# A change to a kernel

A Trainium2 kernel in Tile for eight cores. Each change is traced through the code before it is run; then its result is given, and at the end why.

## The inputs

From the reference program:

~~~python
D_MODEL = 1024
BATCH = 1
SEQ = 512
DEPTH = 2
S5_WIDTH = D_MODEL // 2
S5_GROUP = 16
S5_GROUPS = S5_WIDTH // S5_GROUP
S5_STATE = 64
FOX_HEAD_DIM = 64
FOX_HEADS = (D_MODEL - S5_WIDTH) // FOX_HEAD_DIM
FOX_WIDTH = FOX_HEADS * FOX_HEAD_DIM
Q_BLOCK = 128
EVEN_IN = S5_WIDTH + 3 * FOX_WIDTH + FOX_HEADS
EVEN_MIX = S5_WIDTH + FOX_WIDTH
POOL_WIDTH = D_MODEL // 2
POOL_WINDOWS = (2, 4, 8, 16)
POOL_GROUPS = len(POOL_WINDOWS)
POOL_GROUP_DIM = POOL_WIDTH // POOL_GROUPS
SGU_WIDTH = D_MODEL // 2
SGU_GROUPS = 4
SGU_GROUP_DIM = SGU_WIDTH // SGU_GROUPS
CHUNK = 128
ODD_IN = POOL_WIDTH + 2 * SGU_WIDTH
ODD_MIX = POOL_WIDTH + SGU_WIDTH
D_FF = 4 * D_MODEL
N_EVEN = (DEPTH + 1) // 2
N_ODD = DEPTH // 2
EPS = 1e-6
kernel_name = 'hybrid_s5_fox_pool_sgu'
_first_inputs = setup_float32
_narrow_inputs = setup_float32
~~~

The reference program's inputs, by name, type and shape, before any split over the cores:

~~~text
x: bfloat16 [1, 512, 1024]
mix_pre_g: bfloat16 [2, 1024]
mix_post_g: bfloat16 [2, 1024]
mlp_pre_g: bfloat16 [2, 1024]
mlp_post_g: bfloat16 [2, 1024]
w_in_even: bfloat16 [1, 1024, 2056]
s5_lam_re: bfloat16 [1, 32, 64]
s5_lam_im: bfloat16 [1, 32, 64]
s5_log_dt: bfloat16 [1, 32]
s5_b_re: bfloat16 [1, 32, 64, 16]
s5_b_im: bfloat16 [1, 32, 64, 16]
s5_c_re: bfloat16 [1, 32, 16, 64]
s5_c_im: bfloat16 [1, 32, 16, 64]
s5_d: bfloat16 [1, 512]
s5_w_glu: bfloat16 [1, 512, 512]
fox_b_f: bfloat16 [1, 8]
w_out_even: bfloat16 [1, 1024, 1024]
w_in_odd: bfloat16 [1, 1024, 1536]
pool_w: bfloat16 [1, 4, 128, 128]
pool_scale: bfloat16 [1, 512]
sgu_ln_g: bfloat16 [1, 512]
sgu_ln_b: bfloat16 [1, 512]
sgu_w_s: bfloat16 [1, 4, 128, 128]
sgu_b_s: bfloat16 [1, 4, 128]
w_out_odd: bfloat16 [1, 1024, 1024]
mlp_w1: bfloat16 [2, 1024, 4096]
mlp_w2: bfloat16 [2, 4096, 1024]
~~~

## The kernel

This version passes the check below.

~~~python
import math
import ml_dtypes
import numpy as np
from concourse import bass, mybir
from concourse.libnrt import PhysicalAddress, get_dma_mask_from_physical, logical_to_physical_core_id
ACT = mybir.ActivationFunctionType
ALU = mybir.AluOpType
BF = mybir.dt.bfloat16
F32 = mybir.dt.float32
AX = ("core_a", "core_b", "hbm")
GROUPS = [list(range(8))]
EPS = 1e-6
MAGIC = 12582912.0
TWO_PI = 6.2831850
NM = 73
LN_EXP = "natural_log_exp_and_others"
WINDOWS = (2, 4, 8, 16)
def input_shard_spec():
    return {
        "x": (None, AX, None),
        "s5_lam_re": (None, AX, None),
        "s5_lam_im": (None, AX, None),
        "s5_log_dt": (None, AX),
        "s5_b_re": (None, AX, None, None),
        "s5_b_im": (None, AX, None, None),
        "s5_c_re": (None, AX, None, None),
        "s5_c_im": (None, AX, None, None),
        "s5_d": (None, AX),
        "fox_b_f": (None, AX),
        "mlp_w1": (None, None, AX),
        "mlp_w2": (None, AX, None),
    }
def _to_rank0(arm):
    base = arm.logical - arm.logical % 8
    phys = [logical_to_physical_core_id(base + r, arm.node_id_4, trn_type="TRN2") for r in range(8)]
    masks = [get_dma_mask_from_physical(p, phys[0]) for p in phys]
    return PhysicalAddress.from_phys(phys[0]), masks[arm.logical % 8], sum(m.bit_count() for m in masks)
def _bf(a):
    return np.ascontiguousarray(a.astype(ml_dtypes.bfloat16))
def _const_shared():
    p = np.arange(128)
    ident = np.eye(128, dtype=np.float32)
    tri = np.ones((128, 512), np.float32)
    tri[:, :128] = (p[:, None] <= p[None, :]).astype(np.float32)
    mask = np.where(p[None, :] <= p[:, None], 0.0, -1e30).astype(np.float32)
    return _bf(np.concatenate([ident, tri, mask], axis=1))
def _const_f32():
    t = np.zeros((128, NM + 2), np.float32)
    t[:, :9] = np.arange(9)
    t[:, 9:NM] = 8 * np.arange(64)
    g = (np.arange(128) // 16) % 2
    t[:, NM] = g == 0
    t[:, NM + 1] = g == 1
    return t
def _const_rank():
    out = np.zeros((8, 64, 256 + 256 + 128), np.float32)
    s = np.arange(64)[:, None]
    t = np.arange(64)[None, :]
    for c in range(8):
        for g, w in enumerate(WINDOWS):
            cnt = np.minimum(64 * c + t + 1, w).astype(np.float32)
            own = ((s <= t) & (t - s < w)) / cnt - (s == t)
            out[c, :, g * 64 : (g + 1) * 64] = own
            if c > 0:
                sp = np.arange(16)[:, None] - 16
                halo = (t - sp < w) / float(w)
                at = 256 + g * 64
                out[c, :16, at : at + 64] = halo
        full = np.arange(128)[None, :]
        rows = np.arange(64)[:, None] + 64 * (c % 2)
        out[c, :, 512 : 640] = full <= rows
    return _bf(out)
def kernel(tc, ins, outs):
    nc = tc.nc
    out = outs[0]
    out_rows = out[0] if len(out.shape) == 3 else out
    V, S, G, T = nc.vector, nc.scalar, nc.gpsimd, nc.tensor
    cst_d = nc.inline_tensor(_const_shared(), name="cst_shared")
    cf_d = nc.inline_tensor(_const_f32(), name="cst_f32")
    cr_d = nc.inline_tensor(_const_rank(), name="cst_rank")
    pid = nc.sync.partition_id()
    pid_t = nc.tensor.partition_id()
    pid_v = nc.vector.partition_id()
    S.preload_act_table_set(LN_EXP)
    with (
        tc.sbuf_pool(name="sb", bufs=1) as sb,
        tc.psum_pool(name="ps", bufs=1) as pp,
        tc.manual_schedule(),
    ):
        n_tile = [0]
        def tl(shape, dt=BF, name=None, tag=None, bufs=1):
            n_tile[0] += 1
            nm = name or f"t{n_tile[0]}"
            if tag is None:
                return sb.tile(shape, dt, name=nm)
            return sb.tile(shape, dt, name=nm, tag=tag, bufs=bufs)
        def x8(shape, name=None):
            return tl(shape, BF, name, tag="X8", bufs=3)
        def ps(shape=(128, 512), dt=F32, tag="A", bufs=5):
            n_tile[0] += 1
            return pp.tile(list(shape), dt, name=f"p{n_tile[0]}", tag=tag, bufs=bufs)
        def small(shape, dt=F32):
            return ps(shape, dt, tag="S", bufs=2)
        def warm(n):
            d = ps(tag="D", bufs=1)
            for _ in range(n):
                T.matmul(d[:], lhsT=zeros[:, 0:128], rhs=zeros[:], start=True, stop=True)
        def after(dma, inst):
            tc.add_manual_dep(
                dma.ins, inst.ins.name,
                mybir.DependencyInfo(mybir.DependencyClass.Sync, mybir.DependencyReason.DATA),
                reason="bulk load behind an exchange",
            )
            return dma
        ones = tl([128, 128], name="ones")
        V.memset(ones[:], 1.0 / 1024)
        zeros = tl([128, 512], name="zeros")
        V.memset(zeros[:], 0.0)
        def open_exchange(outs, n):
            block = tc.collective(replica_groups=GROUPS, shared_outs=outs, sems=n)
            return block, block.__enter__()
        def send(x, pieces, form="repeat"):
            block, cc = x
            for (dst, src_, pattern), sem in zip(pieces, cc.sems):
                inc = cc.remote_dma_broadcast_einops(dst, src_, remote_sem=sem, **{form: pattern})
                cc.wait_inc(sem, inc, acquire=[dst])
            block.__exit__(None, None, None)
        idx = tl([128, 8], name="idx")
        V.memset(idx[:], 0.0)
        V.tensor_copy(out=idx[:, 0:2], in_=zeros[:, bass.ds((pid_v // 2) * 2, 2)])
        d_ps = ps(tag="D", bufs=1)
        for at_ in ((pid_t + 7) % 8, (pid_t // 2) * 2):
            T.matmul(d_ps[0:1, 0:8], lhsT=idx[:, bass.ds(at_, 1)], rhs=idx[:], start=True, stop=True)
        hg0 = x8([128, 8, 8, 64], "hg0")
        x_h0 = open_exchange([hg0[:]], 3)
        bb_in = tl([128, 2, 2, 32], name="bb_in")
        km = tl([64, 8, 64], name="km")
        vsc = tl([128, 2, 2, 64], F32, name="vsc")
        o64 = tl([64, 128], name="o64")
        V.memset(bb_in[:], 0.0)
        V.memset(km[:], 0.0)
        V.memset(vsc[:, :, :, 0:1], 0.0)
        V.memset(o64[:], 1.0)
        xs = tl([64, 1024], name="xs")
        nc.sync.dma_start(out=xs[:], in_=ins["x"][0])
        win = ins["w_in_even"][0]
        w_uq = tl([128, 8, 128], name="w_uq")
        w_k = tl([128, 8, 64], name="w_k")
        w_v = tl([128, 8, 65], name="w_v")
        src = lambda at, n: win[:, bass.ds(pid * n + at, n)].rearrange("(k p) c -> p k c", p=128)
        nc.sync.dma_start(out=w_uq[:, :, 0:64], in_=src(0, 64))
        nc.sync.dma_start(out=w_uq[:, :, 64:128], in_=src(512, 64))
        nc.sync.dma_start(out=w_k[:], in_=src(1024, 64))
        nc.sync.dma_start(out=w_v[:, :, 0:64], in_=src(1536, 64))
        nc.sync.dma_start(out=w_v[:, :, 64:65], in_=src(2048, 1))
        cst = tl([128, 768], name="cst")
        nc.scalar.dma_start(out=cst[:, 0:128], in_=cst_d[:, 0:128])
        ident, tri, cmask = cst[:, 0:128], cst[:, 128:640], cst[:, 640:768]
        vecs = tl([76, 128], name="vecs")
        def load_vec(q, i, nm):
            n = 16 if i < 4 else 4
            at = 16 * i if i < 4 else 64 + 4 * (i - 4)
            q.dma_start(out=vecs[at : at + n, :], in_=ins[nm].rearrange("l (k p) -> (l k) p", p=128))
        load_vec(nc.scalar, 0, "mix_pre_g")
        prm = tl([128, 6], name="prm")
        ldt = ins["s5_log_dt"][0].rearrange("(a g) -> g a", a=2)
        for g in range(2):
            nc.gpsimd.dma_start(
                out=prm[64 * g : 64 * g + 64, 4:6], in_=ldt[g : g + 1, :].to_broadcast([64, 2])
            )
        nc.scalar.dma_start(out=prm[:, 0:2], in_=ins["s5_lam_re"][0].rearrange("(a g) p -> (g p) a", a=2))
        nc.scalar.dma_start(out=prm[:, 2:4], in_=ins["s5_lam_im"][0].rearrange("(a g) p -> (g p) a", a=2))
        cf = tl([128, NM + 2], F32, name="cf")
        nc.gpsimd.dma_start(out=cf[:], in_=cf_d[:, :])
        c_in = tl([64, 2, 64], name="c_in")
        for c, nm in enumerate(("s5_c_re", "s5_c_im")):
            nc.gpsimd.dma_start(out=c_in[:, c, :], in_=ins[nm][0].rearrange("g h p -> (g h) p"))
        d_in = tl([64, 1], name="d_in")
        nc.gpsimd.dma_start(out=d_in[:], in_=ins["s5_d"][0].unsqueeze(1))
        bf_in = tl([128, 1], name="bf_in")
        nc.gpsimd.dma_start(out=bf_in[:], in_=ins["fox_b_f"][0:1, :].to_broadcast([128, 1]))
        for c, nm in enumerate(("s5_b_re", "s5_b_im")):
            for g in range(2):
                nc.sync.dma_start(
                    out=bb_in[64 * g : 64 * g + 64, c, :, 16 * g : 16 * g + 16],
                    in_=ins[nm][0].rearrange("(a g) p h -> g p a h", a=2)[g],
                )
        nc.sync.dma_start(out=cst[:, 128:768], in_=cst_d[:, 128:768])
        wglu = tl([128, 8, 512], name="wglu")
        V.memset(wglu[64:128], 0.0)
        wo0 = tl([128, 8, 1024], tag="X16", bufs=1)
        wi1 = tl([128, 8, 1536], name="wi1")
        crk = tl([64, 640], name="crk")
        wpool = tl([128, 4, 128], name="wpool")
        wsgu = tl([64, 4, 128], name="wsgu")
        bsgu = tl([128, 4, 64], name="bsgu")
        wo1 = []
        w1, w2 = [], []
        def load_w1(l):
            w1.append(tl([128, 8, 512], tag="W8", bufs=4))
            return nc.sync.dma_start(out=w1[l][:], in_=ins["mlp_w1"][l].rearrange("(k p) f -> p k f", p=128))
        def load_w2(l):
            w2.append(tl([128, 4, 1024], tag="W8", bufs=4))
            return nc.sync.dma_start(out=w2[l][:], in_=ins["mlp_w2"][l].rearrange("(k p) f -> p k f", p=128))
        def load_attn_window(at):
            after(nc.sync.dma_start(out=wglu[0:64], in_=ins["s5_w_glu"][0].rearrange("(r p) c -> p r c", p=64)), at)
            for i in range(2):
                nc.sync.dma_start(
                    out=wo0[64 * i : 64 * i + 64],
                    in_=ins["w_out_even"][0, 512 * i : 512 * i + 512, :].rearrange("(r p) c -> p r c", p=64),
                )
            load_w1(0)
            load_w2(0)
            for i, nm in enumerate(("mix_post_g", "mlp_pre_g", "mlp_post_g", "pool_scale", "sgu_ln_g", "sgu_ln_b")):
                load_vec(nc.sync, 1 + i, nm)
            nc.sync.dma_start(out=crk[:], in_=cr_d[bass.ds(pid, 1), :, :].rearrange("o s f -> (o s) f"))
            pid2 = pid % 2
            nc.sync.dma_start(
                out=wsgu[:], in_=ins["sgu_w_s"][0][:, bass.ds(pid2 * 64, 64), :].rearrange("g t s -> t g s")
            )
        def load_out_window(at):
            after(load_wi1(0, 4), at)
        def load_wi1(k0, k1):
            return nc.sync.dma_start(
                out=wi1[:, k0:k1, :],
                in_=ins["w_in_odd"][0][128 * k0 : 128 * k1, :].rearrange("(k p) f -> p k f", p=128),
            )
        eps_t = tl([128, 1], F32, name="eps_t")
        V.memset(eps_t[:], EPS)
        hpi_t = tl([128, 1], F32, name="hpi_t")
        V.memset(hpi_t[:], math.pi / 2)
        ep = tl([128, 2, 8, 64], name="ep")
        hp = tl([128, 2, 9, 64], name="hp")
        warm(2)
        x_ps = ps([128, 8, 64], BF)
        for k in range(8):
            T.transpose(x_ps[:, k, :], xs[:, 128 * k : 128 * k + 128], ident[:64, :64])
        gv = tl([128, 76], F32, name="gv")
        gvec = lambda which, l: gv[:, 16 * which + 8 * l : 16 * which + 8 * l + 8]
        rows_b = lambda r, n=8: r.unsqueeze(1).to_broadcast([128, n, 64])
        chan_b = lambda g, n=8: g.unsqueeze(2).to_broadcast([128, n, 64])
        def sums(pieces, extra=()):
            ss = small([128, 64])
            sqs = []
            tot = sum(p.shape[1] for p in pieces) + len(extra)
            i = 0
            for e in extra:
                T.matmul(ss[:], lhsT=ident, rhs=e[:], start=(i == 0), stop=False)
                i += 1
            for p in pieces:
                n = p.shape[1]
                sq = tl([128, 8, 64], tag="sq", bufs=3)
                S.activation(out=sq[:, 0:n], in_=p, func=ACT.Square)
                for k in range(n):
                    T.matmul(ss[:], lhsT=ones[:], rhs=sq[:, k, :], start=(i == 0), stop=(i == tot - 1))
                    i += 1
                    sqs.append(sq[:, k, :])
            return ss, sqs
        def rsqrt(src, bias, p=128, n=64, low=None):
            sv = tl([p, n], F32, tag=f"sv{n}", bufs=2)
            if bias is None:
                S.activation(out=sv[:], in_=src, func=ACT.Ln)
            else:
                S.activation(out=sv[:], in_=src, func=ACT.Ln, bias=bias)
            if low is not None:
                S.activation(out=low, in_=sv[:], func=ACT.Exp, scale=-0.5)
            r = tl([p, n], F32, tag=f"r{n}", bufs=2)
            S.activation(out=r[:], in_=sv[:], func=ACT.Exp, scale=-0.5)
            return r
        KP = ((0, 1), (1, 3), (3, 8))
        NA = 4
        halves = ((V, 0, NA), (G, NA, 8))
        def post(pieces, g, x, eps_row, nxt, n_warm, fill=None):
            ss, _ = sums(pieces, eps_row or ())
            b1 = tl([128, 8, 64], F32, tag="nb", bufs=3)
            b2 = tl([128, 8, 64], tag="b2", bufs=1)
            def products(which):
                k = 0
                for p in pieces:
                    n = p.shape[1]
                    dst, g_ = which
                    V.tensor_tensor(out=dst[:, k : k + n], in0=p, in1=chan_b(g_[:, k : k + n], n), op=ALU.mult)
                    k += n
            products((b1, g) if nxt is None else (b2, nxt[0]))
            rb = None if nxt is None else tl([128, 64], tag="rb", bufs=2)
            low = None if nxt is None else rb[:]
            if eps_row is None:
                r = rsqrt(ss[:], eps_t[:], low=low)
            else:
                r = rsqrt(ss[:], None, low=low)
            if nxt is not None and eps_row is not None:
                products((b1, g))
            xg = None
            if nxt is not None:
                xg = tl([128, 8, 64], tag="xg", bufs=2)
                for i, (a_, b_) in enumerate(KP + ((8, 8),)):
                    if i < 3:
                        V.tensor_tensor(out=b2[:, a_:b_], in0=b2[:, a_:b_], in1=rows_b(rb[:], b_ - a_), op=ALU.mult)
                    if i:
                        a_, b_ = KP[i - 1]
                        V.tensor_tensor(out=xg[:, a_:b_], in0=b2[:, a_:b_], in1=nxt[1][:, a_:b_], op=ALU.add)
                if eps_row is None:
                    products((b1, g))
                xn = tl([128, 8, 64], F32, tag="xT", bufs=2)
            else:
                xn = tl([128, 8, 64], tag="xg", bufs=2)
            def residual():
                for e, a_, b_ in halves:
                    h = slice(a_, b_)
                    e.tensor_tensor(out=b1[:, h], in0=b1[:, h], in1=rows_b(r[:], b_ - a_), op=ALU.mult)
                    e.tensor_tensor(out=xn[:, h], in0=b1[:, h], in1=x[:, h], op=ALU.add)
            if nxt is None:
                rows = lambda t, q: t[:, 2 * q : 2 * q + 2]
                mul = lambda e, q: e.tensor_tensor(out=rows(b1, q), in0=rows(b1, q), in1=rows_b(r[:], 2), op=ALU.mult)
                add = lambda e, q: e.tensor_tensor(out=rows(xn, q), in0=rows(b1, q), in1=rows(x, q), op=ALU.add)
                mul(G, 2)
                add(G, 2)
                mul(V, 0)
                mul(V, 1)
                add(V, 0)
                mul(V, 3)
                add(V, 1)
                add(V, 3)
            if fill is not None:
                fill()
            warm(n_warm)
            return xn, xg, residual
        def gain(x, g):
            ax = tl([128, 8, 64], tag="ax", bufs=1)
            G.tensor_tensor(out=ax[:], in0=x[:], in1=chan_b(g), op=ALU.mult)
            return ax
        def k_pieces(dst, src_):
            return [(dst[:, a_:b_], src_[:, a_:b_], "R p k r -> S p k R r") for a_, b_ in KP]
        xT = tl([128, 8, 64], F32, tag="xT", bufs=2)
        gv_ps = small([128, 16], BF)
        T.transpose(gv_ps[:], vecs[0:16, :], ident[:16, :16])
        ss0, _ = sums([x_ps[:]])
        V.tensor_copy(out=gv[:, 0:16], in_=gv_ps[:])
        xg0 = tl([128, 8, 64], F32, tag="nb", bufs=3)
        V.tensor_tensor(out=xg0[:], in0=x_ps[:], in1=chan_b(gvec(0, 0)), op=ALU.mult)
        r0 = rsqrt(ss0[:], eps_t[:])
        V.tensor_copy(out=xT[:], in_=x_ps[:])
        h0 = tl([128, 8, 64], tag="B1", bufs=4)
        for a_, b_ in KP:
            V.tensor_tensor(out=h0[:, a_:b_], in0=xg0[:, a_:b_], in1=rows_b(r0[:], b_ - a_), op=ALU.mult)
        pf = tl([128, 6], F32, name="pf")
        V.tensor_copy(out=pf[:], in_=prm[:])
        dt = tl([128, 2], F32, name="dt")
        S.activation(out=dt[:], in_=pf[:, 4:6], func=ACT.Exp)
        lr, li = pf[:, 0:2], pf[:, 2:4]
        lrdt = tl([128, 2], F32, name="lrdt")
        V.tensor_tensor(out=lrdt[:], in0=lr, in1=dt[:], op=ALU.mult)
        lmag = tl([128, 2, 9], F32, name="lmag")
        V.tensor_tensor(
            out=lmag[:],
            in0=lrdt[:].unsqueeze(2).to_broadcast([128, 2, 9]),
            in1=cf[:, 0:9].unsqueeze(1).to_broadcast([128, 2, 9]),
            op=ALU.mult,
        )
        mag = tl([128, 2, 9], F32, name="mag")
        S.activation(out=mag[:], in_=lmag[:], func=ACT.Exp)
        turn = tl([128, 2], F32, name="turn")
        V.scalar_tensor_tensor(out=turn[:], in0=li, scalar=1.0 / (2 * math.pi), in1=dt[:], op0=ALU.mult, op1=ALU.mult)
        def wrap(dst, tmp):
            V.tensor_scalar(out=tmp, in0=dst, scalar1=MAGIC, scalar2=MAGIC, op0=ALU.add, op1=ALU.subtract)
            V.tensor_tensor(out=dst, in0=dst, in1=tmp, op=ALU.subtract)
        tmp2 = tl([128, 2], F32, name="tmp2")
        wrap(turn[:], tmp2[:])
        send(x_h0, k_pieces(hg0[:], h0[:]))
        mixT = tl([128, 8, 64], tag="B1", bufs=4)
        yg = tl([128, 8, 64], name="yg")
        G.memset(yg[64:128], 0.0)
        cmsk = tl([64, 2, 2, 64], name="cmsk")
        for g in range(2):
            G.tensor_scalar(
                out=cmsk[:, :, g, :], in0=c_in[:], scalar1=cf[0:64, NM + g : NM + g + 1], scalar2=None, op0=ALU.mult
            )
        den = tl([128, 2, 2], F32, name="den")
        G.tensor_tensor(out=den[:], in0=pf[:, 0:4].rearrange("p (c a) -> p c a", c=2),
                        in1=pf[:, 0:4].rearrange("p (c a) -> p c a", c=2), op=ALU.mult)
        den1 = tl([128, 2], F32, name="den1")
        G.tensor_tensor(out=den1[:], in0=den[:, 0], in1=den[:, 1], op=ALU.add)
        warm(6)
        v_ps = ps([128, 4, 65])
        uq_ps = ps([128, 8, 64])
        k_ps2 = ps([128, 8, 64])
        def project(ka, kb):
            for k in range(ka, kb):
                for b in range(4):
                    T.matmul(
                        v_ps[:, b, :], lhsT=hg0[:, k, 2 * b : 2 * b + 2, :].rearrange("p a b -> p (a b)"), rhs=w_v[:, k, :],
                        start=(k == 0 and b == 0), stop=(k == 7), skip_group_check=True,
                    )
            for k in range(ka, kb):
                mm = T.matmul(uq_ps[:], lhsT=w_uq[:, k, :], rhs=hg0[:, k], start=(k == 0), stop=(k == 7))
            for k in range(ka, kb):
                T.matmul(k_ps2[64:128], lhsT=w_k[:, k, :], rhs=hg0[:, k], start=(k == 0), stop=(k == 7))
            return mm
        load_attn_window(project(*KP[0]))
        ct_ps = small([128, 2, 64], BF)
        for c in range(2):
            T.transpose(ct_ps[:, c, :], cmsk[:, c].rearrange("q g p -> q (g p)"), ident[:64, :64])
        project(*KP[1])
        project(*KP[2])
        ph = tl([128, 2, 2, NM], F32, name="ph")
        V.tensor_tensor(
            out=ph[:, 0],
            in0=turn[:].unsqueeze(2).to_broadcast([128, 2, NM]),
            in1=cf[:, 0:NM].unsqueeze(1).to_broadcast([128, 2, NM]),
            op=ALU.mult,
        )
        wrap(ph[:, 0], ph[:, 1])
        trig = tl([128, 2, 2, NM], F32, name="trig")
        S.preload_act_table(ACT.Sin)
        S.activation(out=ph[:, 1], in_=ph[:, 0], func=ACT.Abs)
        S.activation(out=trig[:, 0], in_=ph[:, 0], func=ACT.Sin, scale=TWO_PI)
        S.activation(out=trig[:, 1], in_=ph[:, 1], func=ACT.Sin, scale=-TWO_PI, bias=hpi_t[:])
        S.preload_act_table_set(LN_EXP)
        rden = tl([128, 2], F32, name="rden")
        V.reciprocal(out=rden[:], in_=den1[:])
        ctT = tl([128, 3, 64], F32, name="ctT")
        V.tensor_copy(out=ctT[:, 0:2], in_=ct_ps[:])
        V.tensor_scalar(out=ctT[:, 2], in0=ct_ps[:, 1], scalar1=-1.0, scalar2=None, op0=ALU.mult)
        am = tl([128, 2, 2, 9], F32, name="am")
        V.tensor_tensor(out=am[:, 0], in0=mag[:], in1=trig[:, 1, :, 0:9], op=ALU.mult)
        V.tensor_tensor(out=am[:, 1], in0=mag[:], in1=trig[:, 0, :, 0:9], op=ALU.mult)
        nrni = tl([128, 2, 2], F32, name="nrni")
        V.tensor_scalar(out=nrni[:, 0], in0=am[:, 0, :, 1], scalar1=-1.0, scalar2=None, op0=ALU.add)
        V.tensor_copy(out=nrni[:, 1], in_=am[:, 1, :, 1])
        qa = tl([128, 2, 2], F32, name="qa")
        qb = tl([128, 2, 2], F32, name="qb")
        V.tensor_tensor(out=qa[:], in0=nrni[:], in1=lr.unsqueeze(1).to_broadcast([128, 2, 2]), op=ALU.mult)
        V.tensor_tensor(out=qb[:], in0=nrni[:], in1=li.unsqueeze(1).to_broadcast([128, 2, 2]), op=ALU.mult)
        q = tl([128, 2, 2], F32, name="q")
        V.tensor_tensor(out=q[:, 0], in0=qa[:, 0], in1=qb[:, 1], op=ALU.add)
        V.tensor_tensor(out=q[:, 1], in0=qa[:, 1], in1=qb[:, 0], op=ALU.subtract)
        V.tensor_tensor(out=q[:], in0=q[:], in1=rden[:].unsqueeze(1).to_broadcast([128, 2, 2]), op=ALU.mult)
        bbt = tl([128, 2, 2, 32], F32, name="bbt")
        bq = tl([128, 2, 2, 32], F32, name="bq")
        qrb = q[:, 0].unsqueeze(2).to_broadcast([128, 2, 32])
        qib = q[:, 1].unsqueeze(2).to_broadcast([128, 2, 32])
        for c in range(2):
            V.tensor_tensor(out=bbt[:, c], in0=bb_in[:, c], in1=qrb, op=ALU.mult)
            V.tensor_tensor(out=bq[:, c], in0=bb_in[:, 1 - c], in1=qib, op=ALU.mult)
        V.tensor_tensor(out=bbt[:, 0], in0=bbt[:, 0], in1=bq[:, 0], op=ALU.subtract)
        V.tensor_tensor(out=bbt[:, 1], in0=bbt[:, 1], in1=bq[:, 1], op=ALU.add)
        def cmul(dst, n, vals, eng, c, neg, between=None, now=True, last=None):
            powers = lambda c_: am[:, c_, :, 0:n].rearrange("p a m -> p m a").unsqueeze(3).to_broadcast([128, n, 2, 32])
            vals_b = lambda c_: vals[:, c_].rearrange("p (a h) -> p a h", a=2).unsqueeze(1).to_broadcast([128, n, 2, 32])
            t = [tl([128, 9, 2, 32], F32, tag="cmG" if eng is G else "cmV", bufs=4 if eng is G else 2)[:, 0:n] for _ in range(2)]
            eng.tensor_tensor(out=t[0], in0=powers(0), in1=vals_b(2 if neg and c else c), op=ALU.mult)
            if between is not None:
                between()
            eng.tensor_tensor(out=t[1], in0=powers(1), in1=vals_b(1 - c), op=ALU.mult)
            o = dst[:, c, 0:n].rearrange("p m (a h) -> p m a h", a=2)
            def combine():
                op = ALU.subtract if c == 0 or neg else ALU.add
                (last or eng).tensor_tensor(out=o, in0=t[0], in1=t[1], op=op)
            if now:
                combine()
            return combine
        bbf = bbt[:].rearrange("p c a h -> p c (a h)")
        bff = tl([128, 1], F32, name="bff")
        V.tensor_copy(out=bff[:], in_=bf_in[:])
        fl = tl([128, 4], F32, name="fl")
        V.tensor_scalar(out=fl[:], in0=v_ps[:, :, 64], scalar1=bff[:], scalar2=None, op0=ALU.add)
        fa = tl([128, 4], F32, name="fa")
        S.activation(out=fa[:], in_=fl[:], func=ACT.Abs)
        fe = tl([128, 4], F32, name="fe")
        S.activation(out=fe[:], in_=fa[:], func=ACT.Exp, scale=-1.0)
        fln = tl([128, 4], F32, name="fln")
        S.activation(out=fln[:], in_=fe[:], func=ACT.Ln, bias=1.0)
        qk = tl([128, 2, 512], name="qk")
        S.activation(out=qk[64:128, 0], in_=uq_ps[64:128].rearrange("p a b -> p (a b)"), func=ACT.Copy, scale=0.125)
        S.copy(out=qk[64:128, 1], in_=k_ps2[64:128].rearrange("p a b -> p (a b)"))
        u = tl([64, 512], name="u")
        S.copy(out=u[:], in_=uq_ps[0:64].rearrange("p a b -> p (a b)"))
        ls = tl([128, 4], F32, name="ls")
        lsp = [tl([128, 4], name=f"lsp{i}") for i in range(2)]
        def forget():
            V.scalar_tensor_tensor(out=ls[:], in0=fl[:], scalar=0.0, in1=fln[:], op0=ALU.min, op1=ALU.subtract)
            V.tensor_copy(out=lsp[0][:], in_=ls[:])
            V.tensor_tensor(out=lsp[1][:], in0=ls[:], in1=lsp[0][:], op=ALU.subtract)
        cmul(ep, 8, bbf, V, 0, False, forget)
        hp_re = cmul(hp, 9, ctT, G, 0, True, None, False)
        cmul(ep, 8, bbf, G, 1, False)
        hp_re()
        hp_im = cmul(hp, 9, ctT, G, 1, True, None, False, V)
        v = tl([128, 4, 64], name="v")
        V.tensor_copy(out=v[:], in_=v_ps[:, :, 0:64])
        d0 = tl([128, 2, 2, 64], F32, name="d0")
        for a in range(2):
            V.tensor_copy(out=d0[:, a], in_=mag[:, a, 8:9].unsqueeze(2).to_broadcast([128, 2, 64]))
        V.memset(d0[:, :, :, 0:1], 0.0)
        d_f = tl([64, 1], F32, name="d_f")
        V.tensor_copy(out=d_f[:], in_=d_in[:])
        x_mix = open_exchange([yg[0:64], mixT[64:128]], 2)
        gm = tl([64, 2, 8, 128], tag="X4", bufs=2)
        g_ps = [small([64, 8, 128], BF) for _ in range(2)]
        def g_transposes(c):
            for m in range(8):
                T.transpose(g_ps[c][:, m, :], ep[:, c, m, :], ident)
        s_ps, nm, sm, pb = {}, {}, {}, {}
        def scores(b):
            n = 128 * (b + 1)
            s_ps[b] = ps()
            T.matmul(s_ps[b][:, 0:n], lhsT=qk[64:128, 0, 128 * b : n], rhs=qk[64:128, 1, 0:n], start=True, stop=False,
                     skip_group_check=True)
            T.matmul(s_ps[b][:, 128 * b : n], lhsT=ident, rhs=cmask, start=False, stop=True, skip_group_check=True)
        f_ps = ps()
        for j in range(4):
            for i in range(2):
                T.matmul(
                    f_ps[:, 128 * j : 512], lhsT=lsp[i][:, j : j + 1].to_broadcast([128, 128]),
                    rhs=tri[:, 0 : 512 - 128 * j], start=(i == 0 and j == 0), stop=(i == 1 and j == 3),
                )
        scores(3)
        g_transposes(0)
        fb = tl([128, 512], F32, tag="F2", bufs=2)
        S.copy(out=fb[:], in_=f_ps[:])
        S.copy(out=gm[:, 0], in_=g_ps[0][:])
        g_transposes(1)
        S.copy(out=gm[:, 1], in_=g_ps[1][:])
        for b in (2, 1, 0):
            scores(b)
        pt = tl([128, 4, 512], tag="X4", bufs=2)
        dg = {}
        def maxima(b):
            n = 128 * (b + 1)
            mx = tl([128, 1], F32)
            V.tensor_tensor_reduce(
                s_ps[b][:, 0:n], s_ps[b][:, 0:n], fb[:, 0:n], 1.0, -3.0e38, ALU.subtract, ALU.max, mx[:]
            )
            nm[b] = tl([128, 1], F32)
            V.tensor_scalar(out=nm[b][:], in0=mx[:], scalar1=-1.0, scalar2=None, op0=ALU.mult)
        def exps(b):
            n = 128 * (b + 1)
            pb[b] = tl([128, 512], tag="pb", bufs=4)
            sm[b] = tl([128, 1], F32)
            S.activation(out=pb[b][:, 0:n], in_=s_ps[b][:, 0:n], func=ACT.Exp, bias=nm[b][:], accum_out=sm[b][:])
        def normal(b):
            rs = tl([128, 1], F32)
            V.reciprocal(out=rs[:], in_=sm[b][:])
            dg[b] = tl([128, 128], tag="dg", bufs=4)
            V.tensor_scalar(out=dg[b][:], in0=ident, scalar1=rs[:], scalar2=None, op0=ALU.mult)
        def values(b, eng):
            n = 128 * (b + 1)
            t_ps = ps([128, 4, 128]) if b == 3 else small([128, 4, 128])
            for j in range(b + 1):
                T.matmul(t_ps[:, j, :], lhsT=pb[b][:, 128 * j : 128 * j + 128], rhs=dg[b][:], start=True, stop=True)
            eng(out=pt[:, 0 : b + 1, 128 * b : n], in_=t_ps[:, 0 : b + 1, :])
        def pv(b):
            n = 128 * (b + 1)
            for j in range(b + 1):
                T.matmul(at_ps[b // 2][64:128, 128 * (b % 2) : 128 * (b % 2) + 128], lhsT=v[:, j, :], rhs=pt[:, j, 128 * b : n],
                         start=(j == 0), stop=(j == b), skip_group_check=True)
        uv = u[:].rearrange("p (c j) -> p c j", j=8)
        U_ps = [ps([128, 2, 64]) for _ in range(2)]
        for c in range(2):
            for a in range(2):
                for j in range(8):
                    T.matmul(
                        U_ps[a][:, c, :], lhsT=gm[32 * a : 32 * a + 32, c, 7 - j, :],
                        rhs=uv[32 * a : 32 * a + 32, :, j], start=(j == 0), stop=(j == 7),
                    )
        for b in (3, 2, 1, 0):
            maxima(b)
            exps(b)
        hp_im()
        warm(3)
        k_ps = small([64, 8, 32])
        for a in range(2):
            cs = slice(32 * a, 32 * a + 32)
            for c in range(2):
                T.matmul(k_ps[cs], lhsT=ep[:, c, 0, cs], rhs=hp[:, c, 0:8, cs], start=(c == 0), stop=(c == 1))
        for a in range(2):
            cs = slice(32 * a, 32 * a + 32)
            S.copy(out=km[cs, :, cs], in_=k_ps[cs])
        sin, cos = trig[:, 0, :, 9:NM], trig[:, 1, :, 9:NM]
        p1 = tl([128, 2, 2, 64], F32, name="p1")
        p2 = tl([128, 2, 2, 64], F32, name="p2")
        for a in range(2):
            for p_, w_ in ((p1, cos), (p2, sin)):
                V.tensor_tensor(
                    out=p_[:, a, :, 1:64], in0=U_ps[a][:, :, 0:63],
                    in1=w_[:, a, 1:64].unsqueeze(1).to_broadcast([128, 2, 63]), op=ALU.mult,
                )
        for r in range(2):
            V.tensor_tensor(
                out=vsc[:, :, r, 1:64], in0=p1[:, :, r, 1:64], in1=p2[:, :, 1 - r, 1:64],
                op=ALU.subtract if r else ALU.add,
            )
        W = tl([128, 2, 2, 64], F32, name="W")
        fl2 = lambda t: t[:].rearrange("p a b c -> p (a b c)")
        V.tensor_tensor_scan(fl2(W), fl2(d0), fl2(vsc), 0.0, ALU.mult, ALU.add)
        V.scalar_tensor_tensor(
            out=km[:, 0], in0=ident[0:64, 0:64], scalar=d_f[:], in1=km[:, 0], op0=ALU.mult, op1=ALU.add
        )
        p3 = tl([128, 2, 2, 64], F32, name="p3")
        p4 = tl([128, 2, 2, 64], F32, name="p4")
        X = tl([128, 2, 2, 64], name="X")
        for r, e in ((0, V), (1, G)):
            e.tensor_tensor(out=p3[:, :, r, :], in0=W[:, :, r, :], in1=cos, op=ALU.mult)
            e.tensor_tensor(out=p4[:, :, r, :], in0=W[:, :, 1 - r, :], in1=sin, op=ALU.mult)
            e.tensor_tensor(out=X[:, :, r, :], in0=p3[:, :, r, :], in1=p4[:, :, r, :], op=ALU.add if r else ALU.subtract)
        for b in (3, 2, 1, 0):
            normal(b)
        warm(4)
        y_ps = ps([64, 64, 8])
        for t in range(8):
            T.matmul(
                y_ps[:, :, t:8], lhsT=km[:, t, :], rhs=uv[:, :, 0 : 8 - t], start=(t == 0), stop=False,
                skip_group_check=True,
            )
        S.preload_act_table(ACT.Gelu_apprx_tanh)
        for c in range(2):
            for a in range(2):
                for j in range(8):
                    T.matmul(
                        y_ps[32 * a : 32 * a + 32, :, j], lhsT=hp[:, c, j + 1, 32 * a : 32 * a + 32], rhs=X[:, a, c, :],
                        start=False, stop=(a == 1 and c == 1 and j == 7), skip_group_check=True,
                    )
        ysd = tl([64, 512], tag="B1", bufs=4)
        S.activation(out=ysd[:], in_=y_ps[:].rearrange("p c j -> p (c j)"), func=ACT.Gelu_apprx_tanh)
        values(3, V.tensor_copy)
        values(2, S.copy)
        values(1, V.tensor_copy)
        values(0, V.tensor_copy)
        at = tl([128, 512], tag="B1", bufs=4)
        at_ps = [ps([128, 256]) for _ in range(2)]
        for h, eng in ((1, S.copy), (0, V.tensor_copy)):
            pv(2 * h + 1)
            pv(2 * h)
            eng(out=at[64:128, 256 * h : 256 * h + 256], in_=at_ps[h][64:128])
        warm(1)
        send(
            x_mix,
            [
                (yg[0:64], ysd[:].rearrange("p (s r) -> p s r", s=8), "R p S r -> S p R r"),
                (mixT[64:128], at[64:128].rearrange("p (s r) -> p s r", s=8), "R p S r -> S p R r"),
            ],
            "rearrange",
        )
        hg = x8([128, 8, 8, 64])
        x_h = open_exchange([hg[:]], 3)
        sgu = {}
        def sgu_prep(d):
            if d == 0:
                sgu_rows()
        def sgu_weights():
            wsm = sgu["wsm"]
            ws_ps = small([64, 2, 4, 64], BF)
            for h in range(2):
                for g in range(4):
                    T.transpose(ws_ps[:, h, g, :], wsm[:, g, 64 * h : 64 * h + 64], ident[:64, :64])
            wst = tl([64, 2, 4, 64], name="wst")
            V.tensor_copy(out=wst[:], in_=ws_ps[:])
            sgu["wst"] = wst
        def sgu_rows():
            wst = sgu["wst"]
            rs_ps = small([128, 4, 64])
            for h in range(2):
                T.matmul(rs_ps[:], lhsT=o64[:], rhs=wst[:, h], start=(h == 0), stop=(h == 1))
            badd = tl([128, 4, 64], F32, name="badd")
            for g in range(4):
                V.scalar_tensor_tensor(
                    out=badd[:, g], in0=rs_ps[:, g], scalar=gv[:, 72 + g : 73 + g], in1=bsgu[:, g], op0=ALU.mult, op1=ALU.add
                )
            sgu["badd"] = badd
        def sgu_mask():
            wsm = tl([64, 4, 128], name="wsm")
            G.tensor_tensor(
                out=wsm[:], in0=wsgu[:], in1=crk[:, 512:640].unsqueeze(1).to_broadcast([64, 4, 128]), op=ALU.mult
            )
            sgu["wsm"] = wsm
        sgu_mask()
        yh = tl([64, 8, 64], F32, tag="F2", bufs=2)
        V.tensor_scalar(out=yh[:], in0=yg[0:64], scalar1=0.5, scalar2=None, op0=ALU.mult)
        gt_ps = [ps([64, 4, 64]) for _ in range(2)]
        tg = tl([64, 8, 64], F32, tag="F2", bufs=2)
        for o in range(8):
            for r in range(8):
                mm = T.matmul(gt_ps[o // 4][:, o % 4, :], lhsT=wglu[:, r, 64 * o : 64 * o + 64], rhs=yg[:, r, :], start=(r == 0), stop=(r == 7))
            if o == 2:
                load_out_window(mm)
            if o % 4 == 3:
                hs = slice(o - 3, o + 1)
                S.activation(out=tg[:, hs], in_=gt_ps[o // 4][:], func=ACT.Tanh, scale=0.5)
                V.scalar_tensor_tensor(out=mixT[0:64, hs], in0=tg[:, hs], scalar=1.0, in1=yh[:, hs], op0=ALU.add, op1=ALU.mult)
        S.preload_act_table_set(LN_EXP)
        gv_ps2 = small([128, 76], BF)
        T.transpose(gv_ps2[:], vecs[:], ident[:76, :76])
        V.tensor_copy(out=gv[:, 16:76], in_=gv_ps2[:, 16:76])
        gg = []
        for a_, b_ in ((gvec(1, 0), gvec(2, 0)), (gvec(3, 0), gvec(0, 1)), (gvec(1, 1), gvec(2, 1))):
            t_ = tl([128, 8], F32)
            V.tensor_tensor(out=t_[:], in0=a_, in1=b_, op=ALU.mult)
            gg.append(t_)
        ax = gain(xT, gvec(2, 0))
        def out_proj(w, m):
            ys = [ps([128, 4, 64]) for _ in range(2)]
            for r0_ in (0, 4):
                for h in range(2):
                    for d in range(4):
                        at_ = 128 * (4 * h + d)
                        for r in range(r0_, r0_ + 4):
                            T.matmul(
                                ys[h][:, d, :], lhsT=w[:, r, at_ : at_ + 128], rhs=m[:, r, :],
                                start=(r == 0 and d == 0), stop=(r == 7), skip_group_check=True,
                            )
            return [y[:] for y in ys]
        xT, xg, rest = post(out_proj(wo0, mixT), gvec(1, 0), xT, None, (gg[0], ax), 7, sgu_weights)
        def mlp(l, xt, xg_, rest, hg, x_h, opener, before, first, late, tail, gnext, ggn, n_warm):
            send(x_h, k_pieces(hg[:], xg_[:]))
            rest()
            nxt = None if gnext is None else (ggn, gain(xt, gnext))
            before()
            rcv = x8([128, 4096])
            x_r = open_exchange([rcv[:]], 3)
            a = tl([128, 4, 512], tag="X4", bufs=2)
            zs = [ps([128, 8, 64]) for _ in range(4)]
            for kh, (ka, kb) in enumerate(KP):
                for m in range(4):
                    for k in range(ka, kb):
                        mm = T.matmul(zs[m][:], lhsT=w1[l][:, k, 128 * m : 128 * m + 128], rhs=hg[:, k], start=(k == 0), stop=(k == 7))
                    if kh == 0 and m == 3:
                        first(mm)
                    if kh == 1 and m == 3:
                        sx, _ = sums([xt[:]])
                        e1 = tl([128, 64], F32, tag="e1", bufs=1)
                        V.tensor_scalar(out=e1[:], in0=sx[:], scalar1=EPS, scalar2=None, op0=ALU.add)
                        e2 = tl([128, 64], F32, tag="e2", bufs=1)
                        V.scalar_tensor_tensor(out=e2[:], in0=e1[:], scalar=EPS, in1=e1[:], op0=ALU.mult, op1=ALU.mult)
                        e2s = [tl([128, 64], tag=f"e2{c}", bufs=1) for c in "hl"]
                        V.tensor_copy(out=e2s[0][:], in_=e2[:])
                        V.tensor_tensor(out=e2s[1][:], in0=e2[:], in1=e2s[0][:], op=ALU.subtract)
                    if kh == 2:
                        rl = tl([128, 512], tag="pb", bufs=4)
                        S.activation(out=rl[:], in_=zs[m][:].rearrange("p a b -> p (a b)"), func=ACT.Relu)
                        V.tensor_tensor(out=a[:, m, :], in0=rl[:], in1=rl[:], op=ALU.mult)
            snd = x8([128, 4096])
            groups = ((0, 5), (5, 2), (7, 1))
            pieces = []
            for d0_, n in groups:
                sl = slice(512 * d0_, 512 * (d0_ + n))
                shp = lambda t: t[:, sl].rearrange("p (s d r) -> p s d r", s=8, d=n)
                pieces.append((shp(rcv), shp(snd), "R p S d r -> S p R d r"))
                zs = {}
                def half(d, ms):
                    if d not in zs:
                        zs[d] = ps([128, 8, 64])
                    for m in ms:
                        at_ = 128 * (d0_ + d)
                        T.matmul(zs[d][:].rearrange("p a b -> p (a b)"), lhsT=w2[l][:, m, at_ : at_ + 128], rhs=a[:, m, :], start=(m == 0), stop=(m == 3))
                if d0_ == 0:
                    half(0, (0, 1, 2))
                    half(1, (0, 1, 2))
                for d in range(n):
                    if d0_ + d == 7:
                        for eng, c in ((S.copy, 0), (V.tensor_copy, 1)):
                            z = ps([128, 4, 64])
                            for m in range(4):
                                T.matmul(z[:], lhsT=w2[l][:, m, 896:1024], rhs=a[:, m, 256 * c : 256 * c + 256], start=(m == 0), stop=(m == 3))
                            eng(out=pieces[-1][1][:, 4 * c : 4 * c + 4, d, :], in_=z[:])
                    else:
                        half(d, (3,) if d0_ == 0 and d < 2 else (0, 1, 2, 3))
                        (V.tensor_copy if (d0_ + d) % 2 else S.copy)(out=pieces[-1][1][:, :, d, :], in_=zs[d][:])
                if d0_ < 7:
                    late(d0_)
            send(x_r, pieces, "rearrange")
            nx = opener()
            ys = []
            for (d0_, n), (r_, _, _) in zip(groups, pieces):
                y = ps([128, n, 64])
                for r in range(8):
                    mm = T.matmul(y[:], lhsT=ident, rhs=r_[:, r], start=(r == 0), stop=(r == 7))
                ys.append(y[:])
            tail(mm)
            return post(ys, gvec(3, l), xt, e2s, nxt, n_warm) + (nx,)
        def mlp0_window(mm):
            after(load_wi1(4, 8), mm)
            nc.sync.dma_start(out=wpool[:], in_=ins["pool_w"][0].rearrange("g c d -> c g d"))
            nc.sync.dma_start(
                out=bsgu[:], in_=ins["sgu_b_s"][0:1, :, bass.ds((pid % 2) * 64, 64)].to_broadcast([128, 4, 64])
            )
            wo1.append(tl([128, 8, 1024], tag="X16", bufs=1))
            half_wo1(0)
        def half_wo1(h):
            return nc.sync.dma_start(
                out=wo1[0][:, 4 * h : 4 * h + 4],
                in_=ins["w_out_odd"][0, 512 * h : 512 * h + 512, :].rearrange("(k p) f -> p k f", p=128),
            )
        def load_wo1(at):
            after(half_wo1(1), at)
        def open_odd():
            xh = x8([16, 8, 512], "xh")
            vall = x8([64, 8, 512], "vall")
            stl = tl([64, 8, 3], F32, name="stl")
            return xh, vall, stl, open_exchange([xh[:], vall[:], stl[:]], 3)
        xT, xg, rest, (xh, vall, stl, x_odd) = mlp(0, xT, xg, rest, hg, x_h, open_odd, lambda: None, mlp0_window, sgu_prep, load_wo1, gvec(0, 1), gg[1], 4)
        rest()
        ax = gain(xT, gvec(2, 1))
        v1_ps = ps([64, 512])
        for k in range(6):
            T.matmul(v1_ps[:], lhsT=xg[:, k, :], rhs=wi1[:, k, 1024:1536], start=(k == 0), stop=False)
        sqs = []
        for a_, b_ in ((NA, 8), (0, NA)):
            sq = tl([128, 8, 64], tag="sq", bufs=3)
            S.activation(out=sq[:, a_:b_], in_=xT[:, a_:b_], func=ACT.Square)
            sqs += [sq[:, k, :] for k in range(a_, b_)]
        sc_ps = small([64, 1])
        for k in range(8):
            T.matmul(sc_ps[:], lhsT=sqs[k], rhs=ones[:, 0:1], start=(k == 0), stop=(k == 7))
        for k in range(6, 8):
            T.matmul(v1_ps[:], lhsT=xg[:, k, :], rhs=wi1[:, k, 1024:1536], start=False, stop=(k == 7))
        ss1 = small([128, 64])
        for k in range(8):
            T.matmul(ss1[:], lhsT=ones[:], rhs=sqs[k], start=(k == 0), stop=(k == 7))
        ln_b = tl([128, 64], F32, name="ln_b")
        ln_c = tl([64, 1], F32, name="ln_c")
        r1b = tl([128, 64], F32, name="r1b")
        r1c = tl([64, 1], F32, name="r1c")
        S.activation(out=ln_c[:], in_=sc_ps[:], func=ACT.Ln, bias=eps_t[0:64, :])
        S.activation(out=r1c[:], in_=ln_c[:], func=ACT.Exp, scale=-0.5)
        S.preload_act_table(ACT.Gelu_apprx_tanh)
        xc_ps = ps([64, 512])
        for k in range(8):
            T.matmul(xc_ps[:], lhsT=xg[:, k, :], rhs=wi1[:, k, 0:512], start=(k == 0), stop=(k == 7))
        u_ps = ps([128, 4, 64])
        for g in range(4):
            for k in range(8):
                T.matmul(u_ps[:, g, :], lhsT=wi1[:, k, 512 + 128 * g : 640 + 128 * g], rhs=xg[:, k, :], start=(k == 0), stop=(k == 7))
        vg = tl([64, 512], tag="B1", bufs=4)
        S.activation(out=vg[:], in_=v1_ps[:], func=ACT.Gelu_apprx_tanh, scale=r1c[:])
        S.preload_act_table_set(LN_EXP)
        st = tl([64, 6], F32, name="st")
        V.bn_stats(out=st[:], in_=vg[:])
        mv = tl([64, 3], F32, name="mv")
        V.bn_aggr(out=mv[:, 0:2], in_=st[:])
        lv = tl([64, 1], F32, name="lv")
        S.activation(out=lv[:], in_=mv[:, 1:2], func=ACT.Ln, bias=eps_t[0:64, :])
        S.activation(out=mv[:, 2:3], in_=lv[:], func=ACT.Exp, scale=-0.5)
        S.activation(out=ln_b[:], in_=ss1[:], func=ACT.Ln, bias=eps_t[:])
        S.activation(out=r1b[:], in_=ln_b[:], func=ACT.Exp, scale=-0.5)
        S.preload_act_table(ACT.Gelu_apprx_tanh)
        xc = tl([64, 512], tag="B1", bufs=4)
        V.tensor_scalar(out=xc[:], in0=xc_ps[:], scalar1=r1c[:], scalar2=None, op0=ALU.mult)
        send(
            x_odd,
            [
                (vall[:], vg[:], "R p f -> S p R f"),
                (stl[:], mv[:], "R p f -> S p R f"),
                (xh[:], xc[48:64, :], "R p f -> S p R f"),
            ],
        )
        hg = x8([128, 8, 8, 64])
        x_h = open_exchange([hg[:]], 3)
        mix1 = tl([128, 8, 64], tag="B1", bufs=4)
        before = (pid_t + 7) % 8
        pl_ps = ps([128, 4, 64])
        for g in range(4):
            T.matmul(
                pl_ps[:, g, :], lhsT=xc[:, 128 * g : 128 * g + 128], rhs=crk[:, 64 * g : 64 * g + 64],
                start=(g == 0), stop=False, skip_group_check=True,
            )
        warm(3)
        for g in range(4):
            T.matmul(
                pl_ps[:, g, :],
                lhsT=xh[:, bass.ds(before, 1), 128 * g : 128 * g + 128].rearrange("p o f -> p (o f)"),
                rhs=crk[0:16, 256 + 64 * g : 320 + 64 * g], start=False, stop=True, skip_group_check=True,
            )
        ur = tl([128, 4, 64], F32, name="ur")
        V.tensor_tensor(out=ur[:], in0=u_ps[:], in1=rows_b(r1b[:], 4), op=ALU.mult)
        ug = tl([128, 4, 64], F32, name="ug")
        pl = tl([128, 4, 64], name="pl")
        S.copy(out=pl[:], in_=pl_ps[:])
        S.activation(out=ug[:], in_=ur[:], func=ACT.Gelu_apprx_tanh)
        stp = tl([64, 2, 3], F32, name="stp")
        V.tensor_copy(out=stp[:], in_=stl[:, bass.ds((pid_v // 2) * 2, 2), :])
        wss = tl([64, 2, 4, 64], name="wss")
        for r in range(2):
            V.tensor_scalar(out=wss[:, r], in0=sgu["wst"][:, r], scalar1=stp[:, r, 2:3], scalar2=None, op0=ALU.mult)
        mu = [tl([64, 2], name=f"mu{i}") for i in range(2)]
        V.tensor_scalar(out=mu[0][:], in0=stp[:, :, 0], scalar1=-1.0, scalar2=None, op0=ALU.mult)
        V.scalar_tensor_tensor(out=mu[1][:], in0=stp[:, :, 0], scalar=-1.0, in1=mu[0][:], op0=ALU.mult, op1=ALU.subtract)
        warm(2)
        yc_ps = ps([128, 4, 64])
        for g in range(4):
            T.matmul(yc_ps[:, g, :], lhsT=wpool[:, g, :], rhs=pl[:, g, :], start=True, stop=True)
        for g in range(4):
            S.activation(out=mix1[:, g], in_=yc_ps[:, g], func=ACT.Copy, scale=gv[:, 64 + g : 65 + g])
        S.preload_act_table_set(LN_EXP)
        ua = tl([128, 4, 64], F32, name="ua")
        ub = tl([128, 4, 64], F32, name="ub")
        G.tensor_tensor(out=ua[:], in0=ug[:], in1=gv[:, 68:72].unsqueeze(2).to_broadcast([128, 4, 64]), op=ALU.mult)
        V.tensor_tensor(out=ub[:], in0=ug[:], in1=sgu["badd"][:], op=ALU.mult)
        ys1 = [ps([128, 4, 64]) for _ in range(2)]
        def out_part(r0_, r1_, hs):
            for h in hs:
                for d in range(4):
                    at_ = 128 * (4 * h + d)
                    for r in range(r0_, r1_):
                        T.matmul(
                            ys1[h][:, d, :], lhsT=wo1[0][:, r, at_ : at_ + 128], rhs=mix1[:, r, :],
                            start=(r == 0 and d == 0), stop=(r == 7), skip_group_check=True,
                        )
        pair = (pid_t // 2) * 2
        mx_ps = ps([128, 4, 64])
        m1 = tl([128, 4, 64], F32, name="m1")
        for r in range(2):
            for i in range(2):
                T.matmul(
                    mx_ps[:], lhsT=mu[i][:, r : r + 1].to_broadcast([64, 128]), rhs=wss[:, r],
                    start=(r == 0 and i == 0), stop=False, skip_group_check=True,
                )
        for g in range(4):
            for r in range(2):
                mm2 = T.matmul(
                    mx_ps[:, g, :],
                    lhsT=vall[:, bass.ds(pair + r, 1), 128 * g : 128 * g + 128].rearrange("p o f -> p (o f)"),
                    rhs=wss[:, r, g, :], start=False, stop=(r == 1), skip_group_check=True,
                )
        out_part(0, 4, (0, 1))
        for h in range(2):
            h2 = slice(2 * h, 2 * h + 2)
            V.tensor_tensor(out=m1[:, h2], in0=mx_ps[:, h2], in1=ua[:, h2], op=ALU.mult)
        for h in range(2):
            h2 = slice(2 * h, 2 * h + 2)
            V.tensor_tensor(out=mix1[:, 4 + 2 * h : 6 + 2 * h], in0=m1[:, h2], in1=ub[:, h2], op=ALU.add)
        after(load_w1(1), mm2)
        out_part(4, 6, (0, 1))
        out_part(6, 8, (0, 1))
        xT, xg, rest = post([y[:] for y in ys1], gvec(1, 1), xT, None, (gg[2], ax), 8)
        og = tl([64, 4, 8, 256], tag="X16", bufs=1)
        def clear_out():
            G.memset(og[:], 0.0)
        def open_out():
            return open_exchange([og[:]], 4)
        xb, _, _, x_out = mlp(1, xT, xg, rest, hg, x_h, open_out, clear_out, lambda mm: after(load_w2(1), mm), lambda d: None, lambda mm: None, None, None, 0)
        fo = [tl([64, 256], name=f"fo{q}") for q in range(4)]
        for q in range(4):
            f_ps2 = ps([64, 2, 128], BF)
            for k in range(2):
                T.transpose(f_ps2[:, k, :], xb[:, 2 * q + k, :], ident)
            (V.tensor_copy if q % 2 else S.copy)(out=fo[q][:], in_=f_ps2[:].rearrange("p k c -> p (k c)"))
        block, cc = x_out
        for arm in tc.SwitchCoreId([mybir.EngineType.Pool], n=256):
            rank = arm.logical % 8
            to, engines, n_engines = _to_rank0(arm)
            for h in range(4):
                cc.remote_dma(
                    og[:, h, rank, :], fo[h][:], remote_sem=cc.sems[h],
                    pid=to.pnc, routing_id=to.rid, dma_engine_mask=engines,
                )
            if rank == 0:
                for h in range(4):
                    cc.wait_inc(cc.sems[h], n_engines, acquire=[og[:, h]])
        block.__exit__(None, None, None)
        for h in range(4):
            (nc.scalar if h % 2 else nc.sync).dma_start(
                out=out_rows[:, 256 * h : 256 * h + 256].rearrange("(r p) f -> p r f", p=64), in_=og[:, h]
            )
~~~

## The check

Each version is built for the chip and then run in the instruction-level simulator with its race detector on. The run must end, and the outputs must be finite and agree with the reference within bounds. A version can fail by a data race, a semaphore race, a deadlock, NaN or inf, wrong values, a read of memory that it has not written, or a refusal by the build. The simulator fills memory that was never written with NaN and refuses most reads of bytes that still belong to an earlier tile. Tile gives a tile its slot at its first write; tiles of one tag take their slots in the order in which the code first writes them, while other ready work may be reordered; a deadlock over slots is found when the kernel is built.

## Change 1, to the kernel above

~~~diff
--- before.py
+++ after.py
@@ -771,9 +771,13 @@
             nx = opener()
             ys = []
             for (d0_, n), (r_, _, _) in zip(groups, pieces):
-                y = ps([128, n, 64])
-                for r in range(8):
-                    mm = T.matmul(y[:], lhsT=ident, rhs=r_[:, r], start=(r == 0), stop=(r == 7))
+                if n == 2:
+                    y = tl([128, n, 64], F32, tag="ysum", bufs=1)
+                    V.tensor_reduce(out=y[:], in_=r_.rearrange("p s d r -> p d r s"), axis=mybir.AxisListType.X, op=ALU.add)
+                else:
+                    y = ps([128, n, 64])
+                    for r in range(8):
+                        mm = T.matmul(y[:], lhsT=ident, rhs=r_[:, r], start=(r == 0), stop=(r == 7))
                 ys.append(y[:])
             tail(mm)
             return post(ys, gvec(3, l), xt, e2s, nxt, n_warm) + (nx,)
~~~

### Trace

1. The diff has one hunk, in the reduction loop of `mlp`. For the group with `n == 2`, that is `(5, 2)`, the tile `y` moves from PSUM tag "A" (5 slots) to a new SBUF tag "ysum" (1 slot, `[128, 2, 64]` F32). Eight identity matmuls become one `V.tensor_reduce` over a permuted view of `rcv`. Groups `(0, 5)` and `(7, 1)` keep PSUM and the matmuls. No semaphore is named.

2. Indices. `sl = slice(512 * d0_, 512 * (d0_ + n))` gives columns 2560 to 3584 of `rcv`, and `"p (s d r) -> p s d r"` with s=8, d=2 leaves r=64. Element strides are s 128, d 64, r 1. The new view has shape [128, 2, 64, 8], strides 64, 1, 128. Output (d=0, r=0) sums offsets 0, 128, ..., 896. Output (0, 32) sums 32, 160, ..., 928. Output (1, 63) sums 127, 255, ..., 1023. Every offset stays inside the 1024 columns. The old `r_[:, r]` fixed s and took [d, r], so summing r=0..7 added the same eight terms. Values match apart from fp32 addition order.

3. Is the operand legal? Partitions remain dim 0, with three free dims behind it, all in SBUF. The reduced axis X is innermost, s. The Trainium skill's page on VectorE says reduction runs along the free dimension, not across partitions; s is a free dimension here. Input is bf16 and output F32, so no low-precision accumulation arises. `mybir` is imported, so the axis name resolves through it; its definition is not printed.

4. Who writes those bytes first? `send(x_r, pieces, "rearrange")` runs before the loop, and for piece 1 does `cc.wait_inc(sem, inc, acquire=[dst])` with dst equal to this `rcv` slice. Could VectorE read before arrival? The reduce reads that acquired slice, so Tile records the dependency on the acquire whichever engine reads. The matmuls for pieces 0 and 2 keep theirs.

5. What of `rcv`'s slot? Tag X8 has three slots: hg0 in 0, hg in 1, rcv in 2, then snd 0, xh 1; `vall` needs one too. `open_odd` is called before the reads, so rcv still holds its slot then. Slot release depends on all accessors of rcv, its readers now T and V. Does a release waiting on V form a cycle? The reduce waits for piece 1's acquire, emitted earlier, and for earlier V copies into `snd`. None needs `vall`, whose first content arrives in the later `send(x_odd, ...)`. The chain runs forward only.

6. "ysum" has one slot and two trips, l=0 and l=1. Readers in `post` are the Square activation in `sums` and the two `products` calls at l=0; at l=1 just the `(b1, g)` call. The l=1 reduce comes long after the l=0 reads and waits for all of them, the Square included, through Tile's release, so slot reuse is ordered.

7. Consumers. `p.shape[1]` is 2, so `sq[:, 0:2]` and `chan_b(g_[:, 5:7], 2)` fit. The V multiply now has two SBUF inputs, both starting at partition 0, so the differing-quadrant hang cannot arise. The same-engine read of `y` after the reduce needs a semaphore; a Tile-managed tile gets it by its tracked write. Square reads F32 SBUF legally.

8. Is `mm` still bound at `tail(mm)`? Groups 0 and 2 take the else branch, so mm is the last matmul of `(7, 1)`, as before. `load_wo1` still hangs behind it, writing wo1 rather than rcv.

9. PSUM tag A loses one tile per `mlp`. Are later tiles hurt? Rotation shifts, but the five "A", two "S" and one "D" banks remain eight, and live demand falls from three `y` tiles to two.

10. Space. Large tags: X8 24, W8 32, wi1 24, X16 16, wglu 8, cmG and cmV about 13.5, X4 8, nb 6, and xT, B1, F2, pb 4 each come to about 148 KiB; the remaining tiles are many and small, roughly 50 KiB. Growth is 512 bytes per partition against about 208 KiB, and the estimate leaves several KiB; allocator padding is not printed.

11. Weighing: no race, cycle, unwritten read or arithmetic change appears. The riskiest new access is the V read of rcv's middle piece, closed by `acquire=[dst]` and by rcv's release covering its readers. Residual doubt is the builder's acceptance of the 4-D reduce. The version is forecast to pass.

Verdict before the run: it passes the check (chance of passing: 87 in 100).

### Result

The version was refused by the build.

~~~text
ValueError: Not enough space for pool "sb" with 208.09375 kb per partition, max_allocated=0 in MemoryType.SB. There was 207.8740234375 kb per partition left
Pool allocated at kernel.py:111
~~~

## Trying a fix

The message sets the request of pool "sb", 208.09375 kb per partition, against the 207.8740234375 kb left. That is 213088 bytes against 212863, an excess of 225. The change adds one SBUF tag to that pool: `y = tl([128, n, 64], F32, tag="ysum", bufs=1)` with `n == 2` takes 2 * 64 * 4 = 512 bytes. Without it the pool needs 212576 bytes and fits with 287 to spare. A repair can give the F32 sums room without a new slot. Tag "nb" already has three slots of 2048 bytes for `xg0` and the `b1` tiles. During a `post` call at the end of `mlp`, only this `y` and that call's `b1` need to be live, so "nb" serves. Storing `y` as bf16 would also fit, but would round the sums.

~~~diff
--- before.py
+++ after.py
@@ -773,5 +773,5 @@
             for (d0_, n), (r_, _, _) in zip(groups, pieces):
                 if n == 2:
-                    y = tl([128, n, 64], F32, tag="ysum", bufs=1)
+                    y = tl([128, n, 64], F32, tag="nb", bufs=3)
                     V.tensor_reduce(out=y[:], in_=r_.rearrange("p s d r -> p d r s"), axis=mybir.AxisListType.X, op=ALU.add)
                 else:
~~~

The pool returns to 212576 bytes, which fits. The order in "nb" becomes `xg0`, `b1`, `y`, `b1`, `b1`, `y`, `b1`; each reused slot had its last reader before its new first write, the deferred `residual` calls included, so no slot cycle is expected. The sums stay F32. What remains is a fault that the space refusal could have hidden, such as the lowering of the permuted `V.tensor_reduce`. That risk is small. Chance of passing: 88 in 100.

The patched version passed the check.

The run confirms that sharing "nb" brings the pool within its limit and that the permuted reduce builds and agrees with the reference; the patched version was not run on a chip. The patch cures the fault and keeps the whole change. It gives up only a slot of its own for `y`, whose reuse now waits for earlier "nb" readers. Tag "F2", idle after `tg`, is another place; no run tested it.

## Why change 1 failed

The deciding rule is the pool's capacity, which the build checks over all tags together; the Trainium skill's SBUF page says about 208 KiB per partition is usable, which this request also exceeds. Before the change the sum for this group lay in a PSUM tile, which cost no SBUF. Moving it gave none back, and a new tag shares no existing slot.

On a chip. The build refuses this version, so no program exists and nothing reaches a chip.

The trace in hindsight. The forecast was wrong, and step 10 is where. Its named tags do add to about 148 KiB (147.5). It then guessed "the remaining tiles are many and small, roughly 50 KiB" and concluded that "the estimate leaves several KiB". The message implies about 60.1 KiB for those tiles before the change. A guess with a margin of a few KiB needed the tile-by-tile byte sum, and every shape, dtype and `bufs` is printed. Tile pads each SBUF tile to a multiple of 32 bytes per partition. The step set the padding aside as not printed, yet it decides the matter: without it the sum is about 1.3 KiB smaller, and the change would seem to fit.

Step 11 then put the residual doubt on the 4-D reduce, which the patched version still uses and the build accepts there.

Step 6 is also incomplete: it lists "just the `(b1, g)` call" as the reader at l=1, but `ss, _ = sums(pieces, eps_row or ())` runs its Square in every `post`. Its ordering conclusion is not affected.

To carry over. When a change adds or enlarges an SBUF tag in a kernel already within a few KiB of the roughly 208 KiB per partition that the Trainium skill gives, add up every tile's bytes, each slot rounded up to 32 bytes per partition, rather than estimating the small ones.
